# A change to a kernel

A Trainium2 kernel in raw Bass. Each change is traced through the code before it is run; then its result is given, and at the end why.

## The inputs

From the reference program:

~~~python
D_MODEL = 1024
BATCH = 1
SEQ = 256
DEPTH = 1
GRID_W = 64
CTX_LEN = 256
HG_HEADS = 4
HG_DK = 128
HG_DV = 128
GLA_HEADS = 4
GLA_DK = 64
GLA_DV = 128
GLA_GATE_RANK = 16
GLA_GATE_NORM = 16.0
HG_KW = HG_HEADS * HG_DK
HG_VW = HG_HEADS * HG_DV
GLA_KW = GLA_HEADS * GLA_DK
GLA_VW = GLA_HEADS * GLA_DV
D_MIX = HG_VW + GLA_VW
CHUNK = 64
PEER_HEADS = 8
PEER_NKEYS = 128
PEER_EXPERTS = PEER_NKEYS * PEER_NKEYS
PEER_DQ = 256
PEER_TOPK = 16
PEER_BLOCK = 128
ALPHA = (2.0 * DEPTH) ** 0.25
BETA = (8.0 * DEPTH) ** -0.25
EPS = 1e-6
LB_FLOOR = 1e-30
IN_SPLITS = (HG_KW, HG_KW, HG_KW, HG_VW, HG_VW, GLA_KW, GLA_KW, GLA_VW, GLA_VW, GLA_GATE_RANK, GLA_GATE_RANK)
D_IN = sum(IN_SPLITS)
IN_SPLIT_POINTS = [int(p) for p in np.cumsum(IN_SPLITS)[:-1]]
DEPTH_2 = 2
Q_BLOCK = 128
D_MIX_2 = D_MODEL
LRU_WIDTH = D_MIX_2 // 2
LRU_BLOCKS = 8
LRU_BLOCK_W = LRU_WIDTH // LRU_BLOCKS
CONV_W = 4
RG_C = 8.0
ATTN_WIDTH = D_MIX_2 - LRU_WIDTH
DIFF_HEADS = 4
DIFF_DH = DIFF_VDIM // 2
def setup_inputs(seed=0):
    out = dict(first_inputs(seed))
    for name, value in second_inputs(seed + 1).items():
        if name != "x":
            out[name + "_2"] = value
    return out
def setup_inputs(seed=0):
    import zlib
    import numpy as np
    out = dict(_drawn_inputs(seed))
    spreads = {}
    factors = {'ctx': 3.005,
     'c_ctx': 3.117,
     'b_ada': 3.127,
     'b_gk': 8.0,
     'hg_norm': 8.0,
     'gla_norm': 8.0,
     'ln1_g_2': 3.965,
     'ln2_g_2': 2.983,
     'gate_a_b_2': 8.0,
     'gate_x_b_2': 8.0,
     'lam_q1_2': 8.0,
     'lam_k1_2': 4.793,
     'lam_k2_2': 3.232,
     'subln_g_2': 8.0,
     'final_g_2': 2.889}
    for name, (base, spread) in spreads.items():
        noise = np.random.default_rng([zlib.crc32(name.encode()), seed]).standard_normal(out[name].shape)
        drawn = base * np.exp(spread * noise) if base else spread * noise
        out[name] = __import__('jax').numpy.asarray(drawn.astype(out[name].dtype))
    for name, factor in factors.items():
        out[name] = (out[name] * factor).astype(out[name].dtype)
    return out
~~~

## The kernel

This version passes the check below. Parts that the changes do not touch are left out, as marked.

~~~python
import math
from contextlib import ExitStack
import numpy as np
import concourse.bass as bass
from concourse import mybir
F32 = mybir.dt.float32
F32R = mybir.dt.float32r
I32 = mybir.dt.int32
U32 = mybir.dt.uint32
ALU = mybir.AluOpType
ACT = mybir.ActivationFunctionType
AX = mybir.AxisListType
P = 128
D = 1024
C = D // P
N = 256
NC = 256
L = N + NC
U = 4
# ... lines 20 to 39 left out
EXPERTS = 8
MORE = 3
WIDE = 2048
ROUNDS = EXPERTS + MORE
# ... lines 44 to 53 left out
    at, out = 0, {}
# ... lines 55 to 61 left out
    def __init__(self, sem):
        self.sem = sem
        self.base = 0
    def at(self, k):
        return self.base + k
    def passed(self, k):
        self.base += k
class Steps:
    def __init__(self, eng, count, start=0):
        self.eng, self.count, self.k, self.start = eng, count, 0, start
# ... lines 72 to 75 left out
class Core:
    def __init__(self, nc, ctx):
        self.nc, self.ctx = nc, ctx
        self.counts = {}
        self.spare = []
        self.norms = 0
        self.bank = [ctx.enter_context(nc.psum_tensor(f"bank{i}", [P, 512], F32)) for i in range(8)]
        self.slot = [ctx.enter_context(nc.sbuf_tensor(f"slot{u}", [P, C, P], F32)) for u in range(U)]
        self.landed = [self.count(f"tile_landed_{u}") for u in range(U)]
        self.tiles_used = self.count("tiles_used")
        self.bank_free = self.count("bank_free")
        self.pair_free = self.count("pair_free")
    def sb(self, ctx, name, shape, dt=F32):
        return ctx.enter_context(self.nc.sbuf_tensor(name, shape, dt))
# ... lines 90 to 97 left out
        for count, k in reached:
# ... lines 99 to 108 left out
    used, free = core.tiles_used, core.bank_free
# ... lines 110 to 112 left out
        def _(sp):
            if rounds > 1:
                with sp.Fori(1, rounds) as i:
                    for u in range(U):
                        sp.wait_ge(used.sem, used.at(1 - U) + i * U + u)
                        core.load_tile(sp, u, tiles(i * U + u))
            for u in range(U):
                sp.wait_ge(used.sem, used.at(T - U + u + 1))
                if next_tiles is not None:
                    core.load_tile(sp, u, next_tiles(u))
        @block.tensor
        def _(pe):
            with pe.Fori(0, rounds) as i:
                for u in range(U):
                    pe.wait_ge(core.landed[u].sem, core.landed[u].at(16) + i * 16)
                    pe.wait_ge(free.sem, free.at(u + 1) + i * U)
                    products(pe, i * U + u, u).then_inc(used.sem, 1)
        @block.vector
        def _(dve):
            with dve.Fori(0, rounds) as i:
                for u in range(U):
                    dve.wait_ge(used.sem, used.at(u + 1) + i * U)
                    evacuate(dve, i * U + u, u).then_inc(free.sem, 1)
# ... lines 136 to 139 left out
class Split:
    def __init__(self, core, ctx, name, source, n):
        self.source = source
        self.high, self.low = (core.sb(ctx, f"{name}_{part}", [P, C, n], F32R) for part in ("high", "low"))
        self.made = False
class Halver:
    def __init__(self, core, ctx, name):
        self.core = core
        self.tile_hi, self.tile_lo = (core.sb(ctx, f"{name}_tile_{part}", [P, 2, C, P], F32R) for part in ("high", "low"))
        self.hi_ready, self.lo_ready, self.hi_used, self.moving_split, self.low_split = (
            core.count(n) for n in ("tile_high_ready", "tile_low_ready", "tile_high_used", "moving_high", "moving_low"))
    def credit(self, act):
        act.sem_inc(self.hi_used.sem, 2)
        act.sem_inc(self.lo_ready.sem, 2)
    def high(self, act, place, i):
        core, u = self.core, place % U
# ... lines 156 to 160 left out
        core, slot = self.core, self.core.slot[place % U]
# ... lines 162 to 167 left out
        core, nc, skip = self.core, self.core.nc, not (opens and closes)
# ... lines 169 to 181 left out
    def split_high(self, act, split):
        for c in range(C):
            self.core.nc.scalar.activation(split.high[:, c, :], split.source[:, c, :], ACT.Copy).then_inc(self.moving_split.sem, 1)
    def split_low(self, dve, split):
        for c in range(C):
            dve.wait_ge(self.moving_split.sem, self.moving_split.at(c + 1))
            self.core.nc.vector.tensor_tensor(split.low[:, c, :], split.source[:, c, :], split.high[:, c, :].bitcast(F32), ALU.subtract)\
                .then_inc(self.low_split.sem, 1)
    def passed(self, tiles, split_moving):
        self.hi_ready.passed(tiles)
        self.hi_used.passed(tiles + 2)
        self.lo_ready.passed(tiles + 2)
        self.moving_split.passed(C if split_moving else 0)
        self.low_split.passed(C if split_moving else 0)
def project_split(core, halver, tiles, T, split, lo, n, evacuate, next_tiles):
    used, free = core.tiles_used, core.bank_free
    rounds = T // U
    fresh = not split.made
    split.made = True
# ... lines 201 to 203 left out
        def _(sp):
            if rounds > 1:
                with sp.Fori(1, rounds) as i:
                    for u in range(U):
                        halver.reload(sp, u, i, tiles(i * U + u))
            if next_tiles is not None:
                for u in range(U):
                    halver.reload(sp, T + u, 0, next_tiles(u))
        @block.scalar
        def _(act):
            halver.credit(act)
            if fresh:
                halver.split_high(act, split)
            with act.Fori(0, rounds) as i:
                for u in range(U):
                    halver.high(act, u, i)
        @block.tensor
        def _(pe):
            if fresh:
                pe.wait_ge(halver.low_split.sem, halver.low_split.at(C))
            with pe.Fori(0, rounds) as i:
                for u in range(U):
                    pe.wait_ge(free.sem, free.at(u + 1) + i * U)
                    halver.products(pe, u, i, lambda c: core.bank[u][:, 0:n], cut(split.high), cut(split.low), True, True)
# ... lines 228 to 259 left out
    mean_ready, centred, squared = core.count("mean_ready"), core.count("centred"), core.count("squared")
    var_ready, std_ready = core.count("var_ready"), core.count("std_ready")
    scaled, shifted, own = core.count("scaled"), core.count("shifted"), core.count("norm_vector_steps")
# ... lines 263 to 267 left out
        def _(pe):
            if centre:
                for c in range(C):
                    last = nc.tensor.matmul(mean[:, 0:n], core.avg[:], x[:, c, 0:n], start=(c == 0), stop=(c == C - 1))
                last.then_inc(mean_ready.sem, 1)
            for c in range(C):
                pe.wait_ge(squared.sem, squared.at(c + 1))
                last = nc.tensor.matmul(var[:, 0:n], core.avg[:], sq[:, c, 0:n], start=(c == 0), stop=(c == C - 1))
            last.then_inc(var_ready.sem, 1)
# ... lines 277 to 315 left out
    shifted.passed(sum(C for g in groups if g[3] is not None))
def kernel_program(nc, a):
    with ExitStack() as ctx:
        core = Core(nc, ctx)
        vec = core.sb(ctx, "vec", [P, NVEC])
        const = core.sb(ctx, "const", [P, 4, P])
        core.avg = core.sb(ctx, "avg", [P, P])
        core.avg_head = core.sb(ctx, "avg_head", [P, P])
        core.zeros = core.sb(ctx, "zeros", [P, P])
        core.vcols = lambda name: vec[:, COLS[name][0]:COLS[name][0] + COLS[name][1]]
        core.col = lambda name, j: vec[:, COLS[name][0] + j:COLS[name][0] + j + 1]
        core.ident = const[:, 0, :]
        core.rot = const[:, 1, :]
        core.iota = const[:, 2, :]
        core.before = const[:, 3, :]
        core.x1 = core.sb(ctx, "x1", [P, C, N])
        core.mod = core.sb(ctx, "mod", [P, 48, 2])
        core.mod2 = core.sb(ctx, "mod2", [P, DEPTH_2 * 48, 1])
        core.c2s = core.sb(ctx, "c2s", [P, C, 1])
        core.gain = core.sb(ctx, "gain", [P, DEPTH_2, 2, C])
        core.rate = core.sb(ctx, "lru_rate", [P, DEPTH_2, 2, 4])
        first_mixer(core, a, vec, const)
        retrieval(core, a)
        core.h = core.sb(ctx, "h", [P, C, N])
# ... lines 340 to 348 left out
def front(core, ctx, a, vec, const):
# ... lines 350 to 353 left out
    high, low, tile_hi, tile_lo = 0, 16, 32, 40
    Z, LA, ZT, K, Q, H, LAT, MASK, ACC, SMALL = 48, 72, 96, 114, 138, 144, 160, 168, 172, 176
    V = tile_hi
    def at(name, kb, shape, dt=F32):
        return nc.alloc_sbuf_tensor_at(name, shape, dt, offset=arena + int(kb * KB))
# ... lines 359 to 402 left out
    T = len(TILES)
    HALVED = 12
# ... lines 405 to 411 left out
    S = core.count
# ... lines 413 to 419 left out
    silued, mean_ready, centred, squared, var_ready, std_ready, rooted, normal, column, modded = (S(n) for n in (
        "vector_silu", "mean_ready", "centred", "squared", "var_ready", "std_ready", "opening_root", "normalised", "mod_columns_made", "mod_added"))
    turned = S("h_by_columns_made")
    h_made, h_high, h_low = S("h_made"), S("moving_high"), S("moving_low")
    hi_ready, lo_ready, hi_used, used, emptied = (S(n) for n in (
# ... lines 425 to 458 left out
    with nc.Block() as block:
# ... lines 460 to 512 left out
        def _(act):
            def tile_high(n):
                u = n % SLOTS
                act.wait_ge(core.landed[u].sem, 16 * (n // SLOTS + 1))
                if n >= 2:
                    act.wait_ge(hi_used.sem, n - 1)
                    act.wait_ge(lo_ready.sem, n - 1)
                nc.scalar.activation(w_hi[:, n % 2], core.slot[u][:], ACT.Copy).then_inc(hi_ready.sem, 1)
# ... lines 521 to 918 left out
        def _(pe):
# ... lines 920 to 954 left out
            def first_pair():
# ... lines 956 to 1132 left out
class CentredParts:
    def __init__(self, core, ctx_sb, name, x, out, gain, shift, banks):
        self.core, self.x, self.out, self.gain, self.shift = core, x, out, gain, shift
        self.mean, self.var = (b[:, 0:N] for b in banks)
        self.xc, self.sq = ctx_sb(f"{name}_centred", [P, C, N]), ctx_sb(f"{name}_squares", [P, C, N])
        self.std, self.rstd = (ctx_sb(f"{name}_{part}", [P, N]) for part in ("std", "rstd"))
        self.mean_ready, self.centred, self.squared, self.var_ready, self.std_ready, self.inverted, self.scaled, self.shifted = (
            core.count(f"{name}_{part}") for part in ("mean_ready", "centre_done", "square_done", "var_done", "std_done", "inverse_done", "scale_done", "shift_done"))
    def tensor_mean(self, pe, c):
        ins = self.core.nc.tensor.matmul(self.mean, self.core.avg[:], self.x[:, c, :], start=(c == 0), stop=(c == C - 1))
# ... lines 1143 to 1171 left out
    def passed(self):
        for count, k in ((self.mean_ready, 1), (self.centred, C), (self.squared, C), (self.var_ready, 1), (self.std_ready, 1), (self.inverted, 1),
                         (self.scaled, C), (self.shifted, C)):
            count.passed(k)
def mixer_to_query(core, a, mix, h, within, halver, split, qt):
# ... lines 1177 to 1187 left out
    loaded, late_loaded, doubled, used, added = core.count("residual_loaded"), core.count("late_out_loaded"), core.count("residual_scaled"), core.tiles_used, core.count("residual_gated")
    tile = [core.slot[t] for t in range(U)] + late
    free, T = core.bank_free, 16
    rounds = T // U
    split.made = True
# ... lines 1193 to 1196 left out
    with nc.Block() as block:
        @block.sync
        def _(sp):
            sp.dma_start(xl[:], a["x"][:, :, NC:L]).then_inc(loaded.sem, 16)
            for t in range(U, C):
                sp.dma_start(tile[t][:].rearrange("p c m -> p (c m)"), a["w_out"][t]).then_inc(late_loaded.sem, 16)
            for u in range(U):
                sp.wait_ge(used.sem, out_used(u + 1))
                core.load_tile(sp, u, a["w_query"][u])
            with sp.Fori(1, rounds) as i:
                for u in range(U):
                    halver.reload(sp, u, i, a["w_query"][i * U + u])
            for u in range(U):
                halver.reload(sp, T + u, 0, a["peer_u"][u])
        @block.tensor
        def _(pe):
# ... lines 1213 to 1215 left out
            def project_two():
# ... lines 1217 to 1220 left out
                for c in range(C):
                    pe.wait_ge(halver.low_split.sem, halver.low_split.at(c + 1))
                    for u in range(2):
# ... lines 1224 to 1226 left out
                        low = nc.tensor.matmul(out, halver.tile_lo[:, u, c, :], split.high[:, c, :], start=False, stop=(c == C - 1))
# ... lines 1228 to 1283 left out
        def _(dve):
# ... lines 1285 to 1287 left out
            def low(c):
                dve.wait_ge(two.shifted.sem, two.shifted.at(c + 1))
                nc.vector.tensor_tensor(split.low[:, c, :], h[:, c, :], split.high[:, c, :].bitcast(F32), ALU.subtract).then_inc(halver.low_split.sem, 1)
# ... lines 1291 to 1326 left out
    for count, k in ((loaded, 16), (late_loaded, 16 * (C - U)), (doubled, C), (used, T), (free, T), (added, C)):
# ... lines 1328 to 1337 left out
EARLY_IN_SPREAD = 12
EARLY = EARLY_IN_CHOICE + EARLY_IN_SPREAD
STAGES = 3
def retrieval(core, a):
    nc = core.nc
    early = nc.dram_tensor("early_activations", [P, EARLY * N], F32, kind="Internal").ap()
    with ExitStack() as ctx:
        sb = lambda name, shape, dt=F32: core.sb(ctx, name, shape, dt)
        with ExitStack() as cg:
            side = core.sb(cg, "picked_or_ada", [P, D])
            picked = side[:, 0:3 * N].rearrange("p (j n) -> p j n", j=3)
            split = Split(core, cg, "h", None, N)
# ... lines 1350 to 1369 left out
def choose(core, a, h, qt, picked, stage, early, within):
# ... lines 1371 to 1373 left out
    at, names = 0, {}
    sets = []
    for tt in range(2):
        at = next(places)
# ... lines 1378 to 1387 left out
        core.count(x) for x in ("keys_loaded", "keys_scored", "choose_vector_steps", "choice_exp", "choice_ready",
                                "choice_turned", "choice_kept", "scores_kept"))
    used, geled = core.tiles_used, core.count("early_gelu")
# ... lines 1391 to 1394 left out
    with nc.Block() as block:
# ... lines 1396 to 1443 left out
        def _(dve):
            steps = Steps(dve, own)
            def pick(tt, s, s_rest, v, vi, vif, cand, cand_rest, top, pos, rc, rcf, last_row, abf, hit, out, tot):
# ... lines 1447 to 1475 left out
                row, place = rcf[:, 0, :], rcf[:, 1, :]
# ... lines 1477 to 1520 left out
    for count, k in ((scored, 8), (own, n_own.pop()), (scores_kept, 8), (expd, 2), (ready, 4), (turned, 2), (kept, 2), (used, TE), (geled, TE)):
# ... lines 1522 to 1527 left out
def spread_weights(core, ctx, a, h, picked, picked_room, weights, stage, early):
# ... lines 1529 to 1532 left out
    R = EARLY_IN_SPREAD // STAGES
# ... lines 1534 to 1539 left out
    used, geled = core.tiles_used, core.count("early_gelu")
# ... lines 1541 to 1562 left out
        def _(dve):
            dve.sem_inc(made.sem, W)
            nc.vector.tensor_scalar(minus, picked[:, 2, :], -1.0, None, ALU.mult).then_inc(negated.sem, 1)
            with dve.Fori(0, R) as i:
                for k in range(G):
                    w, t0 = k % W, i * (G * B) + k * B
                    dve.wait_ge(made.sem, made.at(k + 1) + i * G)
                    nc.vector.tensor_tensor(one_a[:, w], iota_b, first_keys(t0), ALU.is_equal).then_inc(marked.sem, 1)
                    for j in range(B - 1):
                        nc.vector.tensor_scalar(one_b[:, w, j, :], core.iota, picked[:, 1, bass.ds(t0 + j, 1)],
                                                picked[:, 2, bass.ds(t0 + j, 1)], ALU.is_equal, ALU.mult).then_inc(marked.sem, 1)
# ... lines 1574 to 1642 left out
def experts(core, ctx, a, weights, split, side, early):
# ... lines 1644 to 1650 left out
    used = core.tiles_used
    geled, weighed, weigh_steps, act_high = (core.count(n) for n in ("expert_gelu", "expert_weighed", "weigh_steps", "act_high_made"))
    halver = Halver(core, ctx, "expert")
# ... lines 1654 to 1656 left out
    S = DEPTH_2 * 6
# ... lines 1658 to 1667 left out
    with nc.Block() as block:
# ... lines 1669 to 1835 left out
        def _(dve):
            lower = lambda place, i: halver.lower(dve, place, i)
            def weigh(w, n, source, tile, i=0):
                dve.wait_ge(act_high.sem, act_high.at(n - 1) + i) if not isinstance(n, int) or n >= 2 else None
                dve.wait_ge(weighed.sem, weighed.at(n - 1) + i) if not isinstance(n, int) or n >= 2 else None
                row = weights[:, :, bass.ds(tile, 1)].rearrange("p t o -> p (t o)")
# ... lines 1842 to 1856 left out
            def add_tile(t, g=0):
# ... lines 1858 to 1862 left out
                row, by = slots[t % 2][:], core.c2s[:, c, :]
# ... lines 1864 to 1929 left out
def second_block(core, a):
    nc = core.nc
    with ExitStack() as ctx:
        sb = lambda name, shape, dt=F32: core.sb(ctx, name, shape, dt)
        cos = sb("cos", [P, N])
        sin = sb("sin", [P, N])
        hide = sb("hide", [P, 2, N])
        lam = sb("lam", [P, DEPTH_2, 1])
        x = core.x1
        router = sb("router_w", [P, C, EXPERTS])
# ... lines 1940 to 1958 stand in the diff
    def tensor(self, pe):
        for c in range(C):
            pe.wait_ge(self.squared.sem, self.squared.at(c + 1))
            last = self.core.nc.tensor.matmul(self.var, self.core.avg[:], self.sq[:, c, :], start=(c == 0), stop=(c == C - 1))
        last.then_inc(self.var_ready.sem, 1)
    def vector(self, dve):
        nc = self.core.nc
        dve.wait_ge(self.std_ready.sem, self.std_ready.at(1))
        nc.vector.reciprocal(self.rstd[:], self.std[:]).then_inc(self.inverted.sem, 1)
        dve.wait_ge(self.inverted.sem, self.inverted.at(1))
# ... lines 1969 to 1974 stand in the diff
                ready(c)
            self.core.nc.scalar.activation(self.sq[:, c, :], self.x[:, c, :], ACT.Square).then_inc(self.squared.sem, 1)
    def scalar(self, act):
        nc = self.core.nc
        act.wait_ge(self.var_ready.sem, self.var_ready.at(1))
# ... lines 1980 to 1989 stand in the diff
        self.added = core.count("ffn_added")
    def tensor(self, pe):
        pass
    def vector(self, dve):
        dve.wait_ge(self.core.tiles_used.sem, self.products)
# ... lines 1995 to 1997 left out
    def scalar(self, act):
        self.first.squares(act, lambda c: act.wait_ge(self.added.sem, self.added.at(c + 1)))
    def passed(self):
        self.added.passed(C)
class FromExperts:
    def __init__(self, core, x, first, room):
        self.core, self.x, self.first = core, x, first
        self.by_token = room[:, 0:2 * D // N, :].rearrange("p (t k) n -> p t (k n)", t=2)
        self.kept_0, self.kept_1, self.turned, self.joined, self.mean_ready, self.centred, self.squared, self.var_ready = (core.count(n) for n in (
            "retrieved_kept_0", "retrieved_kept_1", "retrieved_turned", "retrieved_joined", "retrieved_mean", "retrieved_centred",
            "retrieved_squared", "retrieved_variance"))
        self.rooted, self.inverted, self.scaled, self.moved, self.gained, self.rated, self.rate_steps = (core.count(n) for n in (
            "retrieved_root", "retrieved_inverse", "retrieved_scaled", "retrieved_moved", "gains_ready", "lru_rate_scalar", "lru_rate_steps"))
        self.gamma, self.beta = core.vcols("ln_gamma1"), core.vcols("ln_beta1")
# ... lines 2012 to 2070 left out
    def scalar(self, act):
        core, nc, x = self.core, self.core.nc, self.x
        for half in range(2):
            out, bank = self.part(0, half)
            nc.scalar.activation(out, bank, ACT.Copy).then_inc(self.kept_0.sem, 1)
# ... lines 2076 to 2080 left out
        nc.scalar.activation(core.rate[:, :, 1, :], core.rate[:, :, 1, :], ACT.Ln, bias=core.col("one", 0)).then_inc(self.rated.sem, 1)
        for c in range(C):
            act.wait_ge(self.centred.sem, self.centred.at(c + 1))
            nc.scalar.activation(self.first.sq[:, c, :], x[:, c, :], ACT.Square).then_inc(self.squared.sem, 1)
        act.wait_ge(self.var_ready.sem, self.var_ready.at(1))
        nc.scalar.activation(self.first.std[:], self.first.var, ACT.Sqrt, bias=core.col("eps", 0)).then_inc(self.rooted.sem, 1)
        for c in range(C):
            act.wait_ge(self.scaled.sem, self.scaled.at(c + 1))
            nc.scalar.activation(self.first.sq[:, c, :], x[:, c, :], ACT.Square, bias=self.beta[:, c:c + 1]).then_inc(self.first.squared.sem, 1)
    def passed(self):
        for count, k in ((self.kept_0, 2), (self.kept_1, 2), (self.turned, 4), (self.joined, C), (self.mean_ready, 1), (self.centred, C), (self.squared, C),
                         (self.var_ready, 1), (self.rooted, 1), (self.inverted, 1), (self.scaled, C), (self.moved, C), (self.gained, 4), (self.rated, 3),
# ... lines 2093 to 2104 stand in the diff
        a, sem = self.a, self.loaded.sem
        sp.dma_start(self.row[:], a["pos"].rearrange("(o n) -> o n", o=1).broadcast_to([P, N])).then_inc(sem, 16)
        sp.dma_start(self.col[:], a["pos_cols"]).then_inc(sem, 16)
        sp.dma_start(self.lv[:], a["lam_rows"].broadcast_to([P, DEPTH_2, 4, DH])).then_inc(sem, 16)
    def vector(self, dve):
        nc, ang, turns = self.core.nc, self.ang, self.turns
# ... lines 2111 to 2140 left out
    def scalar(self, act):
        nc = self.core.nc
        act.wait_ge(self.angle.sem, self.angle.at(1))
        nc.scalar.activation(self.sin[:], self.ang[:], ACT.Sin).then_inc(self.done.sem, 1)
        nc.scalar.activation(self.turns[:], self.ang[:], ACT.Abs).then_inc(self.done.sem, 1)
        act.wait_ge(self.done.sem, self.done.at(2))
        nc.scalar.activation(self.cos[:], self.turns[:], ACT.Sin, scale=-1.0, bias=self.core.col("halfpi", 0)).then_inc(self.done.sem, 1)
        act.wait_ge(self.angle.sem, self.angle.at(2))
        nc.scalar.activation(self.ls[:], self.ls[:], ACT.Exp).then_inc(self.done.sem, 1)
# ... lines 2150 to 2156 stand in the diff
    z = sb("z", [P, 12, N])
# ... lines 2158 to 2169 left out
    junk = sb("att_junk", [P, P])
# ... lines 2171 to 2182 stand in the diff
         "lru_loaded", "out_tiles_loaded", "layer_emptied", "conv_steps", "lru_products", "lru_gates", "lru_scaled",
# ... lines 2184 to 2191 left out
    with nc.Block() as block:
        @block.sync
        def _(sp):
            if pos is not None:
                pos.sync(sp)
            sp.dma_start(wg[:], a["lru_gates"][l]).then_inc(gates_loaded.sem, 16)
# ... lines 2198 to 2204 stand in the diff
            if next_tiles is not None:
                for u in range(U):
                    sp.wait_ge(used.sem, used.at(T - U + u + 1))
# ... lines 2208 to 2229 stand in the diff
                for w in range(2):
# ... lines 2231 to 2233 left out
            def rot(g):
                pe.wait_ge(emptied.sem, emptied.at(2 * g + 6))
# ... lines 2236 to 2283 left out
                        last.then_inc(out_made.sem, 1)
# ... lines 2285 to 2291 stand in the diff
            rot(0)
# ... lines 2293 to 2326 left out
            if router is not None:
                pe.wait_ge(router_loaded.sem, router_loaded.at(16))
                for c in range(C):
                    pe.wait_ge(second.shifted.sem, second.shifted.at(c + 1))
                    last = nc.tensor.matmul(core.bank[3][0:EXPERTS, 0:N], router[:, c, :], h[:, c, :], start=(c == 0), stop=(c == C - 1))
# ... lines 2332 to 2338 stand in the diff
                    ins = nc.scalar.activation(z[:, w, :], bank[:, 0:N], ACT.Copy)
                elif w < 8:
                    ins = nc.scalar.activation(gy[:, w - 4, :], bank[:, 0:N], ACT.Gelu_apprx_tanh)
                elif w < 16:
                    ins = nc.scalar.activation(z[:, w - 4, :], bank[:, 0:N], ACT.Copy)
                else:
                    ins = nc.scalar.activation(v[:, :, (w - 16) * P:(w - 16) * P + P], bank[:, 0:N].rearrange("p (t n) -> p t n", t=2), ACT.Copy)
                ins.then_inc(emptied.sem, 1)
            def exps(g):
                for c in range(2):
                    act.wait_ge(shifted.sem, shifted.at(2 * g + c + 1))
# ... lines 2350 to 2355 stand in the diff
                empty(n)
            for w, (out, bias) in enumerate(((r, f"gate_a_b{l}"), (i_, f"gate_x_b{l}"))):
                for t in range(T4):
                    act.wait_ge(gate_made.sem, gate_made.at(4 * w + t // 2 * 2 + 2))
                    nc.scalar.activation(out[:, t, :], core.bank[4 + 2 * w + t // 2][:, (t % 2) * N:(t % 2) * N + N], ACT.Sigmoid,
                                         bias=core.col(bias, t)).then_inc(gated.sem, 1)
# ... lines 2362 to 2386 left out
            for g in range(H):
                act.wait_ge(flipped.sem, flipped.at(g + 1))
                nc.scalar.activation(pt[:, g], core.bank[g][:, :].rearrange("p (k n) -> p k n", n=N), ACT.Copy).then_inc(flip_kept.sem, 1)
# ... lines 2390 to 2396 left out
            act.wait_ge(o_squared.sem, o_squared.at(8))
# ... lines 2398 to 2403 stand in the diff
            both = lambda t: t[:].rearrange("p (o n) -> p o n", o=1).broadcast_to([P, 2, N])
            def convolve(t):
                dve.wait_ge(emptied.sem, emptied.at(t + 1))
                nc.vector.tensor_scalar(conv[:, t, :], z[:, t, :], core.col(f"conv_w{l}", 12 + t), core.col(f"conv_b{l}", t), ALU.mult, ALU.add)\
# ... lines 2408 to 2412 left out
            def rope(g):
                dve.wait_ge(emptied.sem, emptied.at(2 * g + 6))
# ... lines 2415 to 2493 left out
            for g in range(2):
                dve.wait_ge(o_turned.sem, o_turned.at(g + 1))
                nc.vector.tensor_scalar(mix[:, 4 + 2 * g:6 + 2 * g, :], core.bank[2 + g][:, :].rearrange("p (k n) -> p k n", n=N),
                                        core.col(f"subln_g{l}", 0), 1.0 - lambda_init(l), ALU.mult, ALU.mult).then_inc(heads_mixed.sem, 1)
# ... lines 2498 to 2501 left out
            second.vector(dve)
    for count, k in ((gates_loaded, 16), (out_loaded, 16 * C), (emptied, T), (conved, 16), (gate_made, 8), (gated, 8), (lru_scaled, 4),
                     (lru_exp, 1), (lru_tanh, 1), (lru_sq, 1), (lru_ready, 1), (lru_root, 1), (lru_in, 2), (scanned, 4), (lru_mixed, 1), (half_turned, 4),
                     (half_used, 4), (roped, 4), (scored, 8), (softened, 16), (shifted, 8), (expd, 16), (finished, 16), (mixed, 8), (flipped, 4),
# ... lines 2506 to 2511 stand in the diff
        core.landed[u].passed(16 * (T // U))
# ... lines 2513 to 2524 stand in the diff
    silued, ready, own = core.count("ffn_silu"), core.count("ffn_hidden"), core.count("ffn_vector_steps")
    R1, R2 = 2 * FT // U, FT // U
    R = R1 + R2
    with nc.Block() as block:
        @block.sync
        def _(sp):
            with sp.Fori(1, R1) as i:
                for u in range(U):
                    halver.reload(sp, u, i, gu[u % 2, i * 2 + u // 2])
            with sp.Fori(0, R2) as i:
                for u in range(U):
                    halver.reload(sp, U * R1 + u, i, down[i * U + u])
            for u in range(U):
                halver.reload(sp, U * R + u, 0, next_tiles(u))
# ... lines 2539 to 2545 stand in the diff
                        pe.wait_ge(free.sem, free.at(u // 2 + 1) + i * 2)
                    halver.products(pe, u, i, lambda c: core.bank[u][:, 0:N], lambda c: split.high[:, c, :], lambda c: split.low[:, c, :],
# ... lines 2548 to 2555 left out
        def _(act):
# ... lines 2557 to 2559 left out
            def round_(place, i, before, here):
                for u in range(U):
                    halver.high(act, place + u, i)
                    if u == 1 and before is not None:
                        silu(1, before)
# ... lines 2565 to 2571 stand in the diff
            round_(U * R1, 0, R1 - 1, False)
            with act.Fori(1, R2) as i:
                round_(U * R1, i, None, False)
        @block.vector
        def _(dve):
            def hidden(w, i):
# ... lines 2578 to 2580 left out
                nc.vector.tensor_tensor(whole[:, w, :], sg[:, w, :], core.bank[2 * w + 1][:, 0:N], ALU.mult).then_inc(own.sem, 1)
# ... lines 2582 to 2584 left out
                nc.vector.tensor_tensor(lo, whole[:, w, :], hi.bitcast(F32), ALU.subtract).then_inc(ready.sem, 1)
            def round_(place, i, before, here):
                for u in range(U):
                    halver.lower(dve, place + u, i)
                    if u == 1 and before is not None:
# ... lines 2590 to 2596 stand in the diff
            round_(U * R1, 0, R1 - 1, False)
            with dve.Fori(1, R2) as i:
                round_(U * R1, i, None, False)
    used.passed(U * R)
    free.passed(FT)
# ... lines 2602 to 2608 stand in the diff
    nc = core.nc
    sb = lambda name, shape, dt=F32: core.sb(ctx, name, shape, dt)
    shares, place_cols, first = sb("shares", [P, 2, EXPERTS]), sb("place_cols", [P, 2, EXPERTS]), sb("first", [P, ROUNDS + 1])
    table, ht = sb("round_table", [1, ROUNDS + 2], I32), sb("h_tokens", [P, 2, D])
# ... lines 2613 to 2619 left out
    sq, std, rstd = sb("end_squares", [P, C, N]), sb("end_std", [P, N]), sb("end_rstd", [P, N])
# ... lines 2621 to 2628 left out
    gu, down = a["moe_gu"], a["moe_d"]
# ... lines 2630 to 2648 left out
    hi_ready, lo_ready, used = core.count("wide_high_ready"), core.count("wide_low_ready"), core.count("wide_used")
# ... lines 2650 to 2663 left out
    with nc.Block() as block:
# ... lines 2665 to 2683 left out
        def _(pe):
            by_tile = lambda b: core.bank[b][:, :].rearrange("p (t m) -> p t m", t=4)
            def products(k, n, out, high, low, opens, closes):
# ... lines 2687 to 3099 left out
~~~

## The check

Each version is built for the chip and then run in the instruction-level simulator with its race detector on. The run must end, and the outputs must be finite and agree with the reference within bounds. A version can fail by a data race, a semaphore race, a deadlock, NaN or inf, wrong values, a read of memory that it has not written, or a refusal by the build. The simulator fills memory that was never written with NaN and refuses most reads of bytes that still belong to an earlier tile. The race detector takes semaphore waits and drains, with what follows from them, as order. Queue order serves between TensorE's matmuls and transposes, except in the row-tile case below; on another engine it does not order a compute instruction's write after an earlier compute instruction's read, whatever the distance. It also counts as data races, when nothing orders them, two engines on one PSUM bank and 32-partition quadrant, reads included; two matmuls from different row tiles of one tiling mode into one bank and quadrant; and two Pool instructions in which different Q7 cores both read or both write the same 16 partitions, the cores being counted from each operand's start partition. A wait on an engine's compute instruction covers its earlier compute instructions. Most reads of SBUF or PSUM bytes last written under another tensor's name are refused, padding included.

## Change 1, to the kernel above

~~~diff
--- before.py
+++ after.py
@@ -1940,19 +1940,23 @@
         for l in range(DEPTH_2):
             m = lambda s, l=l: core.mod2[:, 48 * l + 8 * s:48 * l + 8 * s + 8, 0]
             moe = l % 2 == 1
-            with ExitStack() as c1:
-                mix_layer(core, c1, a, l, x, m, cos, sin, hide, lam, None if moe else lambda u: a["ffn_gu"][u % 2, u // 2], router if moe else None)
-            with ExitStack() as c1:
-                if moe:
+            with ExitStack() as c2:
+                split = Split(core, c2, f"layer_{l}", core.h, N)
+                with ExitStack() as c1:
+                    mix_layer(core, c1, a, l, x, m, cos, sin, hide, lam, None if moe else lambda u: a["ffn_gu"][u % 2, u // 2], router if moe else None, split)
+                if not moe:
+                    with ExitStack() as c1:
+                        feed_forward(core, c1, a["ffn_gu"], a["ffn_d"], lambda u: a["w_in_2"][20 + u], split)
+            if moe:
+                with ExitStack() as c1:
                     routed_feed_forward(core, c1, a, x, m(5))
-                else:
-                    feed_forward(core, c1, a["ffn_gu"], a["ffn_d"], lambda u: a["w_in_2"][20 + u])
 def lambda_init(l):
     return 0.8 - 0.6 * float(np.exp(-0.3 * l))
 class NormParts:
-    def __init__(self, core, ctx, name, x, out, gain, shift, bank):
+    def __init__(self, core, ctx, name, x, out, gain, shift, bank, room, halver, split, whole, splits=0):
         self.core, self.x, self.out, self.gain, self.shift, self.var = core, x, out, gain, shift, bank[:, 0:N]
-        self.sq = core.sb(ctx, f"{name}_squares", [P, C, N])
+        self.halver, self.split, self.whole, self.splits = halver, split, whole, splits
+        self.sq = room[:, 0:C, :]
         self.std, self.rstd = (core.sb(ctx, f"{name}_{part}", [P, N]) for part in ("std", "rstd"))
         self.squared, self.var_ready, self.std_ready, self.inverted, self.scaled, self.shifted = (core.count(f"{kind}_{part}") for kind in (name.rsplit("_", 1)[0],) for part in (
             "squared", "var_ready", "std_ready", "inverted", "scaled", "shifted"))
@@ -1969,6 +1973,22 @@
         for c in range(C):
             nc.vector.scalar_tensor_tensor(self.out[:, c, :], self.x[:, c, :], self.gain[:, c:c + 1], self.rstd[:], ALU.mult, ALU.mult)\
                 .then_inc(self.scaled.sem, 1)
+            if self.split is not None and c >= 2:
+                self.low(dve, c - 2)
+        if self.split is not None:
+            self.low(dve, C - 2)
+            self.low(dve, C - 1)
+    def low(self, dve, c):
+        nc, split, halver = self.core.nc, self.split, self.halver
+        if self.whole:
+            dve.wait_ge(self.shifted.sem, self.shifted.at(c + 1))
+            ins = nc.vector.tensor_tensor(split.low[:, c, :], self.out[:, c, :], split.high[:, c, :].bitcast(F32), ALU.subtract)
+        else:
+            dve.wait_ge(self.scaled.sem, self.scaled.at(c + 1))
+            dve.wait_ge(halver.moving_split.sem, halver.moving_split.at(self.splits + c + 1))
+            ins = nc.vector.scalar_tensor_tensor(split.low[:, c, :], self.out[:, c, :], self.shift[:, c:c + 1], split.high[:, c, :].bitcast(F32),
+                                                 ALU.add, ALU.subtract)
+        ins.then_inc(halver.low_split.sem, 1)
     def squares(self, act, ready=None):
         for c in range(C):
             if ready is not None:
@@ -1980,10 +2000,18 @@
         nc.scalar.activation(self.std[:], self.var, ACT.Sqrt, bias=self.core.col("eps", 0)).then_inc(self.std_ready.sem, 1)
         for c in range(C):
             act.wait_ge(self.scaled.sem, self.scaled.at(c + 1))
-            nc.scalar.activation(self.out[:, c, :], self.out[:, c, :], ACT.Identity, bias=self.shift[:, c:c + 1]).then_inc(self.shifted.sem, 1)
+            if self.split is not None:
+                nc.scalar.activation(self.split.high[:, c, :], self.out[:, c, :], ACT.Identity, bias=self.shift[:, c:c + 1])\
+                    .then_inc(self.halver.moving_split.sem, 1)
+            if self.whole:
+                nc.scalar.activation(self.out[:, c, :], self.out[:, c, :], ACT.Identity, bias=self.shift[:, c:c + 1]).then_inc(self.shifted.sem, 1)
     def passed(self):
-        for count, k in ((self.squared, C), (self.var_ready, 1), (self.std_ready, 1), (self.inverted, 1), (self.scaled, C), (self.shifted, C)):
+        for count, k in ((self.squared, C), (self.var_ready, 1), (self.std_ready, 1), (self.inverted, 1), (self.scaled, C),
+                         (self.shifted, C if self.whole else 0)):
             count.passed(k)
+        if self.split is not None:
+            self.halver.moving_split.passed(C)
+            self.halver.low_split.passed(C)
 class FromFeedForward:
     def __init__(self, core, x, first, gate, products):
         self.core, self.x, self.first, self.gate, self.products = core, x, first, gate, products
@@ -2093,12 +2121,12 @@
                          (self.rate_steps, 3)):
             count.passed(k)
 class Positions:
-    def __init__(self, core, ctx, a, cos, sin, hide, lam):
+    def __init__(self, core, ctx, a, cos, sin, hide, lam, room):
         self.core, self.a, self.cos, self.sin, self.hide, self.lam = core, a, cos, sin, hide, lam
         sb = lambda name, shape, dt=F32: core.sb(ctx, name, shape, dt)
-        self.row, self.col, self.rowc, self.colc = sb("pos_row", [P, N], I32), sb("pos_col", [P, 2], I32), sb("chunk_row", [P, N], I32), sb("chunk_col", [P, 2], I32)
-        self.rowf, self.rowcf, self.colcf = sb("pos_f", [P, N]), sb("chunk_row_f", [P, N]), sb("chunk_col_f", [P, 2])
-        self.turns, self.ang = sb("turns", [P, N]), sb("ang", [P, N])
+        self.row, self.rowc = (room[:, k, :].bitcast(I32) for k in range(2))
+        self.rowf, self.rowcf, self.turns, self.ang = (room[:, k, :] for k in range(2, 6))
+        self.col, self.colc, self.colcf = sb("pos_col", [P, 2], I32), sb("chunk_col", [P, 2], I32), sb("chunk_col_f", [P, 2])
         self.lv, self.lp, self.ls = sb("lv", [P, DEPTH_2, 4, DH]), sb("lp", [P, DEPTH_2 * 2, DH]), sb("ls", [P, DEPTH_2 * 2])
         self.loaded, self.own, self.angle, self.done = (core.count(n) for n in ("positions_loaded", "positions_vector_steps", "angles_ready", "sines_ready"))
     def sync(self, sp):
@@ -2150,7 +2178,7 @@
     def passed(self):
         for count, k in ((self.loaded, 48), (self.own, self.steps.k), (self.angle, 2), (self.done, 4)):
             count.passed(k)
-def mix_layer(core, ctx, a, l, x, mods, cos, sin, hide, lam, next_tiles, router):
+def mix_layer(core, ctx, a, l, x, mods, cos, sin, hide, lam, next_tiles, router, split):
     nc = core.nc
     H, T4 = 4, 4
     sb = lambda name, shape, dt=F32: core.sb(ctx, f"{name}_{l}", shape, dt)
@@ -2171,12 +2199,15 @@
     sums, roots = sb("att_sums", [P, H, 2]), sb("att_roots", [P, H, 2])
     normed = sb("att_normed", [P, H, 2, P])
     h = core.h
-    first = NormParts(core, ctx, f"before_{l}", x, h, core.gain[:, l, 0], mods(0), core.bank[5 if l == 0 else 0])
+    halver = Halver(core, ctx, f"layer_{l}")
+    first = NormParts(core, ctx, f"before_{l}", x, h, core.gain[:, l, 0], mods(0), core.bank[5 if l == 0 else 0], z, halver, split, True)
     opening = FromExperts(core, x, first, s) if l == 0 else FromFeedForward(core, x, first, core.mod2[:, 40:48, 0], core.tiles_used.at(0))
-    second = NormParts(core, ctx, f"after_{l}", x, h, core.gain[:, l, 1], mods(3), core.bank[0])
-    pos = Positions(core, ctx, a, cos, sin, hide, lam) if l == 0 else None
+    second = NormParts(core, ctx, f"after_{l}", x, h, core.gain[:, l, 1], mods(3), core.bank[0], z, halver, None if l == 1 else split, l == 1, C)
+    pos = Positions(core, ctx, a, cos, sin, hide, lam, s[:, 8:16, :]) if l == 0 else None
     ORDER = [0, 1, 2, 3, 8, 12, 9, 13, 10, 14, 11, 15, 16, 17, 18, 19, 4, 5, 6, 7]
     T = len(ORDER)
+    HALVED = [n for n in range(T) if ORDER[n] < 16]
+    K = len(HALVED)
     (gates_loaded, out_loaded, emptied, conved, gate_made, gated, lru_scaled, lru_exp, lru_tanh, lru_sq, lru_ready, lru_root,
      lru_in, scanned, lru_mixed, half_turned, half_used, roped, scored, softened, shifted, expd, finished, mixed, flipped, flip_kept, o_made, o_squared, o_rooted,
      o_recip, o_normed, o_turned, heads_mixed, out_made, out_added) = (core.count(n) for n in (
@@ -2198,7 +2229,10 @@
             if router is not None:
                 sp.dma_start(router[:], a["router"]).then_inc(router_loaded.sem, 16)
             for n in range(4, T):
-                sp.wait_ge(used.sem, used.at(n - 3))
+                if n - 4 in HALVED:
+                    sp.wait_ge(halver.lo_ready.sem, halver.lo_ready.at(HALVED.index(n - 4) + 3))
+                else:
+                    sp.wait_ge(used.sem, used.at(n - 3))
                 core.load_tile(sp, n % U, a["w_in_2"][ORDER[n] + 20 * l])
                 if n >= 8 and n < 16:
                     sp.dma_start(wo[n - 8][:].rearrange("p c m -> p (c m)"), a["w_out_2"][n - 8 + 8 * l]).then_inc(out_loaded.sem, 16)
@@ -2208,22 +2242,32 @@
                     core.load_tile(sp, u, next_tiles(u))
         @block.tensor
         def _(pe):
+            def first_pair():
+                for u in range(2):
+                    pe.wait_ge(halver.hi_ready.sem, halver.hi_ready.at(u + 1))
+                    pe.wait_ge(halver.lo_ready.sem, halver.lo_ready.at(u + 3))
+                for c in range(C):
+                    pe.wait_ge(halver.low_split.sem, halver.low_split.at(c + 1))
+                    for u in range(2):
+                        out = core.bank[u][:, 0:N]
+                        nc.tensor.matmul(out, halver.tile_hi[:, u, c, :], split.high[:, c, :], start=(c == 0), stop=False)
+                        high = nc.tensor.matmul(out, halver.tile_hi[:, u, c, :], split.low[:, c, :], start=False, stop=False)
+                        low = nc.tensor.matmul(out, halver.tile_lo[:, u, c, :], split.high[:, c, :], start=False, stop=(c == C - 1))
+                        if c == C - 1:
+                            high.then_inc(halver.hi_used.sem, 1)
+                            low.then_inc(used.sem, 1)
             def tile(n):
                 w, u, bank = ORDER[n], n % U, core.bank[n % 2]
-                pe.wait_ge(core.landed[u].sem, core.landed[u].at(16 * (n // U + 1)))
-                if n >= 2:
-                    pe.wait_ge(emptied.sem, emptied.at(n - 1))
+                pe.wait_ge(emptied.sem, emptied.at(n - 1))
                 if w < 16:
-                    for c in range(C):
-                        if n == 0:
-                            pe.wait_ge(first.shifted.sem, first.shifted.at(c + 1))
-                        last = nc.tensor.matmul(bank[:, 0:N], core.slot[u][:, c, :], h[:, c, :], start=(c == 0), stop=(c == C - 1))
+                    halver.products(pe, HALVED.index(n), 0, lambda c: bank[:, 0:N], lambda c: split.high[:, c, :], lambda c: split.low[:, c, :], True, True)
                 else:
+                    pe.wait_ge(core.landed[u].sem, core.landed[u].at(16 * (n // U + 1)))
                     for tt in range(2):
                         for c in range(C):
                             last = nc.tensor.matmul(bank[:, tt * P:tt * P + P], h[:, c, tt * P:tt * P + P], core.slot[u][:, c, :],
                                                     start=(c == 0), stop=(c == C - 1))
-                last.then_inc(used.sem, 1)
+                    last.then_inc(used.sem, 1)
             def gates():
                 pe.wait_ge(gates_loaded.sem, gates_loaded.at(16))
                 pe.wait_ge(conved.sem, conved.at(16))
@@ -2285,7 +2329,8 @@
             opening.tensor(pe)
             first.tensor(pe)
             idle_products(core, 7, 3)
-            for n in range(6):
+            first_pair()
+            for n in range(2, 6):
                 tile(n)
             gates()
             tile(6)
@@ -2332,7 +2377,16 @@
                 last.then_inc(logits_made.sem, 1)
         @block.scalar
         def _(act):
+            def tile_high(n):
+                if n not in HALVED:
+                    return
+                k, u = HALVED.index(n), n % U
+                act.wait_ge(core.landed[u].sem, core.landed[u].at(16 * (n // U + 1)))
+                act.wait_ge(halver.hi_used.sem, halver.hi_used.at(k + 1))
+                act.wait_ge(halver.lo_ready.sem, halver.lo_ready.at(k + 1))
+                nc.scalar.activation(halver.tile_hi[:, k % 2], core.slot[u][:], ACT.Copy).then_inc(halver.hi_ready.sem, 1)
             def empty(n):
+                tile_high(n + 2)
                 act.wait_ge(used.sem, used.at(n + 1))
                 w, bank = ORDER[n], core.bank[n % 2]
                 if w < 4:
@@ -2350,6 +2404,9 @@
                     for tt in range(2):
                         j = 4 * g + 2 * c + tt
                         nc.scalar.activation(s[:, j, :], s[:, j, :], ACT.Exp, bias=mx[:, j:j + 1], accum_out=tot[:, j:j + 1]).then_inc(expd.sem, 1)
+            halver.credit(act)
+            tile_high(0)
+            tile_high(1)
             opening.scalar(act)
             first.scalar(act)
             for n in range(6):
@@ -2398,6 +2455,16 @@
             nc.scalar.activation(sums[:], sums[:], ACT.Sqrt, scale=1.0 / P, bias=core.col("eps", 0)).then_inc(o_rooted.sem, 1)
             second.squares(act, lambda c: act.wait_ge(out_added.sem, out_added.at(c + 1)))
             second.scalar(act)
+        @block.gpsimd
+        def _(pool):
+            for k, n in enumerate(HALVED):
+                if k >= 2:
+                    pool.wait_ge(used.sem, used.at(HALVED[k - 2] + 1))
+                pool.wait_ge(halver.hi_ready.sem, halver.hi_ready.at(k + 1))
+                for c in range(0, C, 4):
+                    last = nc.gpsimd.tensor_tensor(halver.tile_lo[:, k % 2, c:c + 4, :], core.slot[n % U][:, c:c + 4, :],
+                                                   halver.tile_hi[:, k % 2, c:c + 4, :].bitcast(F32), ALU.subtract)
+                last.then_inc(halver.lo_ready.sem, 1)
         @block.vector
         def _(dve):
             flat = lambda t: t[:].rearrange("p t n -> p (t n)")
@@ -2506,6 +2573,7 @@
                      (flip_kept, 4), (o_made, 2), (o_squared, 8), (o_rooted, 1), (o_recip, 1), (o_normed, 2), (o_turned, 2), (heads_mixed, 2),
                      (out_made, 4), (out_added, 8), (used, T)):
         count.passed(k)
+    halver.passed(K, False)
     if router is not None:
         router_loaded.passed(16)
     for u in range(U):
@@ -2513,12 +2581,11 @@
     for part in (opening, first, second, pos):
         if part is not None:
             part.passed()
-def feed_forward(core, ctx, gu, down, next_tiles):
+def feed_forward(core, ctx, gu, down, next_tiles, split):
     nc = core.nc
     hid_hi = core.sb(ctx, "hid_high", [P, FT, N], F32R)
     hid_lo = core.sb(ctx, "hid_low", [P, FT, N], F32R)
     whole = core.sb(ctx, "hid_whole", [P, 2, N])
-    split = Split(core, ctx, "ffn", core.h, N)
     halver = Halver(core, ctx, "ffn")
     sg = core.sb(ctx, "silu", [P, 2, N])
     used, free = core.tiles_used, core.pair_free
@@ -2539,7 +2606,6 @@
         @block.tensor
         def _(pe):
             zero_banks(core, pe, range(4, 8))
-            pe.wait_ge(halver.low_split.sem, halver.low_split.at(C))
             with pe.Fori(0, R1) as i:
                 for u in range(U):
                     if u % 2 == 0:
@@ -2565,7 +2631,6 @@
                     if u == 3 and here:
                         silu(0, i)
             halver.credit(act)
-            halver.split_high(act, split)
             round_(0, 0, None, True)
             with act.Fori(1, R1) as i:
                 round_(0, i, i - 1, True)
@@ -2590,7 +2655,6 @@
                         hidden(1, before)
                     if u == 3 and here:
                         hidden(0, i)
-            halver.split_low(dve, split)
             round_(0, 0, None, True)
             with dve.Fori(1, R1) as i:
                 round_(0, i, i - 1, True)
@@ -2602,7 +2666,7 @@
     silued.passed(FT)
     ready.passed(FT)
     own.passed(FT)
-    halver.passed(U * R, True)
+    halver.passed(U * R, False)
     for u in range(U):
         core.landed[u].passed(16 * R)
 def routed_feed_forward(core, ctx, a, x, gate):
~~~

### Trace

1. The hunks in order.
- second_block: one `Split` per layer encloses `mix_layer` and `feed_forward`. The routed part runs outside it.
- NormParts init: `sq` becomes `room[:, 0:C, :]`, a view of `z`, and halver, split, whole and splits are added.
- NormParts.vector: `low(c)` trails `scaled` by two.
- NormParts.scalar: a write of `split.high[:, c]` comes before the in-place shift of `out[:, c]`. `passed` follows.
- Positions: six [P, N] buffers become `s[:, 8:14]`.
- mix_layer: a halver, `HALVED` and `K`. SP waits on `lo_ready`, PE gets `first_pair` and split products, ACT gets `tile_high`, and Pool makes `tile_lo`.
- feed_forward: its own split and its `low_split` wait go.

2. Tile indices. `ORDER` has w<16 at n = 0..11 and 16..19, so K = 16 and n=16 has k=12. `k % 2` equals `n % 2` throughout. The slot is `n % U` on ACT and Pool.

3. Can the tile pipeline deadlock?
- Start: `credit` puts `hi_used` and `lo_ready` at base+2. `tile_high(0)` waits for base+1 and `tile_high(1)` for base+2, and both pass once landed. Pool k=0,1 brings `lo_ready` to base+4, and `first_pair` wants 3 and 4.
- Middle: `empty(5)` calls `tile_high(7)`, which needs `hi_used` at base+8, that is 2 plus tiles 0..5. PE has issued those before `gates()`. Slot 3's reload (n=7) waits `lo_ready.at(6)`, tile 3, which Pool has made.
- Last: `tile_high(16)` sits in `empty(14)`. SP's load of n=16 waits `used.at(13)`, tile 12, which does not need `empty(14)`. k=12 needs `hi_used` at 13, tile 10. `tile(19)` needs `emptied` 18, from `empty(17)`, which makes tile 19's high part first.
No cycle shows.

4. Are the half tiles reused safely? ACT rewrites `tile_hi[k%2]` after `hi_used.at(k+1)` (PE's products with the high tile k-2) and `lo_ready.at(k+1)` (Pool's read of k-2). Pool rewrites `tile_lo` after `used.at(HALVED[k - 2] + 1)`; in `first_pair` the last `low` product carries that increment. Inside `halver.products` the increments are left out; `project_split` calls it without adding one, so it evidently increments `used` itself. Both Pool halves start at partition 0, and the increment on the second covers the first. SP reloads a slot after Pool read it, and Pool had waited on ACT's `hi_ready`, so ACT's read is covered too. The last refill waits on `used` 17..20, whose products follow those reads.

5. Can `lo_ready` be raced by its two incrementers? ACT's credit comes first on ACT, and Pool increments only after `hi_ready`, which ACT raises later. They are ordered.

6. Counts. Layer 0's second norm waits `moving_split.at(C + c + 1)`, after the first norm's 8. Each norm's `passed` adds 8 to both split counts and `halver.passed(K, False)` adds none. In layer 1 only the first norm has a split. `shifted` advances by 0 for layer 0's second norm, which emits none. Its only visible waiter there, the router, exists in layer 1 only. The totals agree.

7. Does `sq` in `z` meet other users? `squares` and `opening.scalar` write z[:, 0:8]; PE reads them for the variance. `empty` overwrites z[:, w] after waiting `used`, raised by a later PE product, so the read is done. At the end, squares waits `out_added`, which follows the output products and DVE's earlier reads of `z`. The name is the same tensor. This closes.

8. Positions in `s[:, 8:14]`: `by_token` takes s[:, 0:8], which is disjoint. Scores reach s[:, 8:] for later heads, after rope, which needs cos and sin. The precise wait is in lines left out, so no fault is claimed.

9. PSUM: layer 1's first norm uses bank 0 for `var` and `first_pair` writes bank 0. ACT's Sqrt read precedes `std_ready`, then scaled, shifted and `low_split`, on which PE waits. Ordered.

10. Second norm of layer 0. `split.high` is rewritten after `var_ready`, a PE instruction later than every product that read it. `low` computes (h + shift) - high after waiting `scaled` and `moving_split`. Here `h` is never shifted, but `feed_forward` reads only the split, and the block end separates it from that writing. Values hold.

11. First norm, `whole=True`, split given, both layers. ACT per c:
`act.wait_ge(self.scaled.sem, self.scaled.at(c + 1))`
`nc.scalar.activation(self.split.high[:, c, :], self.out[:, c, :], ACT.Identity, ...)` reads h[:, c], 1024 bytes per partition, and increments `moving_split`.
`nc.scalar.activation(self.out[:, c, :], self.out[:, c, :], ACT.Identity, ...)` writes the same h[:, c].
What orders that write after the first instruction's read? Both are on ACT. The check takes queue order as order only between TensorE instructions; on another engine it does not order a write after an earlier read, whatever the distance. There is no wait on `moving_split` between them. The next wait, `scaled.at(c + 2)`, comes after the write and is DVE's count. DVE's own wait in `low` is on `shifted`, which is downstream. At c=0, c=4 and c=7 the pair is identical. The second activation's own in-place read is a single instruction and is not the matter.

12. Could another engine close it indirectly? The write needs only `scaled.at(c + 1)`, raised by DVE from its reciprocal and product, which never depend on `moving_split` for this c. In whole mode `low` does not wait on `moving_split` at all. So no path exists. Before the change, ACT's only read of h[:, c] here was inside the in-place instruction, so the hazard is new. The Trainium skill's page "ScalarE: Activation LUTs" says back-to-back ACTIVATEs overlap by about 93 ns, so adjacent ones are not fully separated.

13. Remaining places. `feed_forward` losing its `low_split` wait is covered by the block end after `mix_layer`. SBUF grows by 32 KiB (halver 16, split 16) less 16 KiB of squares and, in layer 0, 6 KiB of position buffers. The full total cannot be formed from the printed lines. Pool operands are all SBUF and DVE's new instructions keep legal shapes.

14. Ranking. The unordered read and write of h[:, c] in the first norm is met early in layer 0, on every schedule, before the first projection. The values would likely be right on an in-order engine, but the detector should report it. The residual risks are SBUF space and the possibility that such a neighbour pair is tolerated. The forecast is a data race.

Verdict before the run: it fails with a data race (chance of passing: 14 in 100).

### Result

The version passed the check.

## Why change 1 passed

A near version failed with a data race:

~~~text
RaceCondition: Single-core race (core 0)
READ(layer_0_high) without proper synchronization with prior op WRITE(layer_0_high) which is Activation instruction #1085, but this READ is only synchronized with Activation instructions through #1084.
Prior Instruction I-11769 : ACT Activation wait:S[gate_clamped]>=9 out=[dt.float32r@layer_0_high_set:[[2048, 128], [1, 256]]] in=[dt.float32@h_set:[[2048, 128], [1, 256]], dt.float32@mod2_set+24:[[96, 128], [1, 1]], 1, 0] func=ActivationFunctionType.Identity  update:S[moving_high]++1
[cut]
~~~

From that version to this one:

~~~diff
--- before.py
+++ after.py
@@ -1954,7 +1954,7 @@
     return 0.8 - 0.6 * float(np.exp(-0.3 * l))
 class NormParts:
-    def __init__(self, core, ctx, name, x, out, gain, shift, bank, room, halver, split, whole):
+    def __init__(self, core, ctx, name, x, out, gain, shift, bank, room, halver, split, whole, splits=0):
         self.core, self.x, self.out, self.gain, self.shift, self.var = core, x, out, gain, shift, bank[:, 0:N]
-        self.halver, self.split, self.whole = halver, split, whole
+        self.halver, self.split, self.whole, self.splits = halver, split, whole, splits
         self.sq = room[:, 0:C, :]
         self.std, self.rstd = (core.sb(ctx, f"{name}_{part}", [P, N]) for part in ("std", "rstd"))
@@ -1986,5 +1986,5 @@
         else:
             dve.wait_ge(self.scaled.sem, self.scaled.at(c + 1))
-            dve.wait_ge(halver.moving_split.sem, halver.moving_split.at(c + 1))
+            dve.wait_ge(halver.moving_split.sem, halver.moving_split.at(self.splits + c + 1))
             ins = nc.vector.scalar_tensor_tensor(split.low[:, c, :], self.out[:, c, :], self.shift[:, c:c + 1], split.high[:, c, :].bitcast(F32),
                                                  ALU.add, ALU.subtract)
@@ -2203,5 +2203,5 @@
     first = NormParts(core, ctx, f"before_{l}", x, h, core.gain[:, l, 0], mods(0), core.bank[5 if l == 0 else 0], z, halver, split, True)
     opening = FromExperts(core, x, first, s) if l == 0 else FromFeedForward(core, x, first, core.mod2[:, 40:48, 0], core.tiles_used.at(0))
-    second = NormParts(core, ctx, f"after_{l}", x, h, core.gain[:, l, 1], mods(3), core.bank[0], z, halver, None if l == 1 else split, l == 1)
+    second = NormParts(core, ctx, f"after_{l}", x, h, core.gain[:, l, 1], mods(3), core.bank[0], z, halver, None if l == 1 else split, l == 1, C)
     pos = Positions(core, ctx, a, cos, sin, hide, lam, s[:, 8:16, :]) if l == 0 else None
     ORDER = [0, 1, 2, 3, 8, 12, 9, 13, 10, 14, 11, 15, 16, 17, 18, 19, 4, 5, 6, 7]
~~~

The easiest place to break is the second norm of layer 0. It shares `moving_split` with the first norm, inside one block. `passed` moves the base only after the block, so when the second norm begins, the count already stands at base + 8. Its first high part brings base + 9.

The line that keeps it right is `dve.wait_ge(halver.moving_split.sem, halver.moving_split.at(self.splits + c + 1))`, with `C` passed as `splits`. For c = 0 it waits for base + 9, for c = 7 base + 16.

The near version waited `at(c + 1)`, base + 1 to base + 8, all met by the first norm. DVE could then read `split.high` before ACT rewrote it. The message agrees: the prior write is an Identity into `layer_0_high`, with its bias at `mod2_set+24`, that is `mods(3)`, c = 0. DVE was ordered only through Activation #1084, while the write is #1085. #1084 is likely the Sqrt that raises `std_ready`. `scaled` cannot help, since DVE raises it itself.

The rule is from the code and the message: a wait orders only the increments it needs. `low_split` needs no offset here, because its consumer sits in the later block. The chip was not run.

The trace in hindsight. Step 11 went wrong, and steps 12 and 14 built on it. It took the read of `self.out[:, c, :]` by the high activation and the write by `nc.scalar.activation(self.out[:, c, :], self.out[:, c, :], ACT.Identity, ...)` as a reportable pair. It set aside the second activation's own read as "not the matter". The run reported nothing there.

A likely reason is that the writer reads exactly the bytes it writes, so its own read stands between the earlier read and the write. The message does not settle this. The stated check rule, read literally, points the other way, so the trace's certainty on every schedule was too much. In step 12, an overlap of about 93 ns between ACTIVATEs does not show a write passing an earlier read. The same page set calls ScalarE's queue strict FIFO, and each element is read by the second activation before it is written.

Step 6 had the deciding offset right, but treated it as a tally and never asked what `at(c + 1)` would have let through.

To carry over. When two stages in one block raise the same count and the base moves only after the block, check that the later stage's waits add the earlier stage's increments. Do not call an in-place instruction after a same-engine read of exactly its own bytes a certain report: this run gave none.
